# A change to a kernel

A Trainium2 kernel in raw Bass. Each change is traced through the code before it is run; then its result is given, and at the end why.

## The inputs

From the reference program:

~~~python
D_MODEL = 1024
BATCH = 1
SEQ = 256
DEPTH = 2
SB_HEADS = 8
SB_HEAD_DIM = D_MODEL // SB_HEADS
SB_WIDTH = SB_HEADS * SB_HEAD_DIM
SB_BLOCK = 128
S5_WIDTH = D_MODEL // 2
S5_GROUP = 16
S5_GROUPS = S5_WIDTH // S5_GROUP
S5_STATE = 64
S5_DT_MIN = 1e-3
S5_DT_MAX = 1e-1
EVEN_IN = 4 * SB_WIDTH + 2 * S5_WIDTH
EVEN_MIX = SB_WIDTH + S5_WIDTH
GLA_HEADS = 4
GLA_KEY = D_MODEL // 2
GLA_VAL = D_MODEL
GLA_DK = GLA_KEY // GLA_HEADS
GLA_DV = GLA_VAL // GLA_HEADS
GLA_RANK = 16
GLA_TAU = 16.0
GLA_CHUNK = 64
ODD_IN = 2 * GLA_KEY + 2 * GLA_VAL + GLA_RANK
N_EVEN = (DEPTH + 1) // 2
N_ODD = DEPTH // 2
EPS = 1e-6
ATT_PATTERNS = ((128, 1), (512, 4), (2048, 16))
N_ATT_GROUPS = 3
ATT_HEADS_PER_GROUP = 4
ATT_HEAD_DIM = 128
ATT_QKV = N_ATT_GROUPS * ATT_HEADS_PER_GROUP * ATT_HEAD_DIM
ATT_OUT = ATT_HEADS_PER_GROUP * ATT_HEAD_DIM
ATT_BLOCK = 128
RET_HEADS = 4
RET_QK_DIM = D_MODEL // RET_HEADS
RET_V_DIM = D_MODEL // RET_HEADS
RET_QK = RET_HEADS * RET_QK_DIM
def setup_inputs(seed=0):
    out = dict(first_inputs(seed))
    for name, value in second_inputs(seed + 1).items():
        if name != "x":
            out[name + "_2"] = value
    return out
def setup_inputs(seed=0):
    import zlib
    import numpy as np
    out = dict(_drawn_inputs(seed))
    spreads = {}
    factors = {'even_norm_g': 3.888,
     'sb_q_norm_g': 8.0,
     'sb_k_norm_g': 8.0,
     's5_lambda_re': 64.0,
     's5_lambda_im': 38.144,
     's5_log_dt': 39.336,
     's5_b_re': 54.432,
     's5_b_im': 55.984,
     's5_c_re': 54.288,
     's5_c_im': 53.336,
     's5_b_glu': 8.0,
     'odd_norm_g': 2.777,
     'gla_b_gate': 2.793,
     'gla_o_norm_g': 5.865,
     'norm_w_2': 8.0,
     'b_ada_2': 8.0,
     'ret_gn_w_2': 8.0,
     'final_norm_w_2': 32.703}
    for name, (base, spread) in spreads.items():
        noise = np.random.default_rng([zlib.crc32(name.encode()), seed]).standard_normal(out[name].shape)
        drawn = base * np.exp(spread * noise) if base else spread * noise
        out[name] = __import__('jax').numpy.asarray(drawn.astype(out[name].dtype))
    for name, factor in factors.items():
        out[name] = (out[name] * factor).astype(out[name].dtype)
    return out
~~~

## The kernel

This version passes the check below. Parts that the changes do not touch are left out, as marked.

~~~python
import math
from contextlib import ExitStack
import numpy as np
import concourse.bass as bass
from concourse import mybir
F32 = mybir.dt.float32
F32R = mybir.dt.float32r
I32 = mybir.dt.int32
ALU = mybir.AluOpType
ACT = mybir.ActivationFunctionType
AX = mybir.AxisListType.X
P = 128
KP = 2
NRAW, NHL = 5, 3
# ... lines 15 to 28 left out
class Queue:
    def __init__(self, sem):
        self.sem, self.count, self.ops, self.seen = sem, 0, [], {}
    def wait(self, *tokens):
        for tok in tokens:
            if tok is None:
                continue
            if isinstance(tok, (list,)):
                self.wait(*tok)
                continue
            sem, val = tok
            if self.seen.get(id(sem), 0) < val:
                self.seen[id(sem)] = val
                self.ops.append(("w", sem, val))
    def do(self, fn, *after, inc=True):
        self.wait(*after)
        if inc:
            self.count += 1
            self.ops.append(("i", fn, self.sem, 1))
            return (self.sem, self.count)
        self.ops.append(("n", fn))
        return None
    def dma(self, fn, slot, *after):
        self.wait(*after)
        slot[1] += 16
        self.ops.append(("i", fn, slot[0], 16))
        return (slot[0], slot[1])
# ... lines 56 to 65 left out
        self.ap, self.free, self.held = ap, [], False
def program(nc, t, out):
    ctx = ExitStack()
    with ctx:
        def sb(name, shape, dt=F32):
            return ctx.enter_context(nc.sbuf_tensor(name, shape, dt))
        def sem(name):
            return ctx.enter_context(nc.semaphore(name))
        def slotsem(name):
            return [sem(name), 0]
        X = sb("X", [P, 2, 1024])
        HTh, HTl = sb("HTh", [P, 8, 256], F32R), sb("HTl", [P, 8, 256], F32R)
        YTh, YTl = sb("YTh", [P, 12, 256], F32R), sb("YTl", [P, 12, 256], F32R)
        RAW = sb("RAW", [P, NRAW, KP * 512])
        WH, WL = sb("WH", [P, NHL, KP * 512], F32R), sb("WL", [P, NHL, KP * 512], F32R)
        TK = sb("TK", [P, 2, 2, 512])
        CI = sb("CI", [P, 256])
# ... lines 83 to 85 left out
        AR = sb("AR", [P, ARW])
        IDENT, ONES = CI[:, 0:128], CI[:, 128:256]
        G = [Bank(ctx.enter_context(nc.psum_tensor(f"G{i}", [P, 512], F32))) for i in range(4)]
        B = [Bank(ctx.enter_context(nc.psum_tensor(f"B{i}", [P, 512], F32))) for i in range(4)]
        sp, ac, pe, dv, gp = (Queue(sem(n)) for n in ("q_sp", "q_act", "q_pe", "q_dve", "q_pool"))
        s_raw = [slotsem(f"s_raw{i}") for i in range(NRAW)]
        s_ada = [slotsem(f"s_ada{i}") for i in range(8)]
        s_out = [slotsem(f"s_out{i}") for i in range(2)]
        small = [0]
        def cols(n):
            small[0] += n
            assert small[0] <= 896
            return SM[:, small[0] - n:small[0]]
        class Arena:
            def __init__(self, base=0):
                self.at = base
            def take(self, *dims):
                n = int(np.prod(dims))
                a = AR[:, self.at:self.at + n]
                self.at += n
                assert self.at <= ARW, self.at
                if len(dims) == 2:
                    a = a.rearrange("p (a b) -> p a b", a=dims[0])
                elif len(dims) == 3:
                    a = a.rearrange("p (a b c) -> p a b c", a=dims[0], b=dims[1])
                return a
        def load(dst, src, name):
            return ac.dma(lambda: nc.scalar.dma_start(dst, src), slotsem(name))
        def load_p(dst, src, name):
            return gp.dma(lambda: nc.gpsimd.dma_start(dst, src), slotsem(name))
        def const(name):
            o, w = CONST[name]
            return t["consts"][:, o:o + w]
        def tt(q, e, out_, a, b, op, *after):
            return q.do(lambda: e.tensor_tensor(out_, a, b, op), *after)
        def vtt(out_, a, b, op, *after):
            return tt(dv, nc.vector, out_, a, b, op, *after)
        def pool(fn, *after):
            return gp.do(fn, *after, (gp.sem, gp.count) if gp.count else None)
        def gtt(out_, a, b, op, *after):
            return pool(lambda: nc.gpsimd.tensor_tensor(out_, a, b, op), *after)
# ... lines 127 to 130 left out
        def stt(out_, a, s, b, op0, op1, *after):
            return dv.do(lambda: nc.vector.scalar_tensor_tensor(out=out_, in0=a, scalar=s, in1=b, op0=op0, op1=op1),
                         *after)
        def act(out_, a, f, *after, **kw):
            return ac.do(lambda: nc.scalar.activation(out_, a, f, **kw), *after)
        def mm(out_, l, r, start, stop, *after, inc=False, **kw):
            return pe.do(lambda: nc.tensor.matmul(out_, l, r, start=start, stop=stop, **kw), *after, inc=inc)
        def tr(out_, in_, *after, inc=False):
            return pe.do(lambda: nc.tensor.transpose(out_, in_, IDENT), *after, inc=inc)
        nb = [0]
        def bank():
            nb[0] += 1
            while B[nb[0] % 4].held:
                nb[0] += 1
            return B[nb[0] % 4]
        def everything():
            return [(q.sem, q.count) for q in (ac, pe, dv, gp) if q.count]
        pieces = []
        def block(w, kc, c0, n, start=0, order=None):
# ... lines 150 to 152 left out
        def out_block(w, kc, start=0, order=None):
            order = list(order or range(start, kc, KP))
# ... lines 155 to 163 left out
        GLA_K = (6, 0, 2, 4)
        for _, c0 in L0_ORDER:
# ... lines 166 to 170 left out
        for _, c0, n in L1_ORDER:
            block(WO, 8, c0, n)
        out_block(WOO, 8, order=GLA_K)
# ... lines 174 to 190 left out
        def issue_load(n):
            src, w = pieces[n]
            dst = RAW[:, n % NRAW, 0:KP * w].rearrange("p (c n) -> p c n", c=KP)
# ... lines 194 to 204 left out
        tasks = []
# ... lines 206 to 211 left out
        def finish(g):
            while g in tasks:
                tick()
        at = [0, 0]
        def gemm(hi, lo, k0, kc, ready, epilogue, extra=None, pick=None, banks=None, start=0, final=True,
                 order=None):
            if banks is None:
                banks = [G[2 * (at[1] % 2)], G[2 * (at[1] % 2) + 1]]
                at[1] += 1
            n0 = at[0]
            w = pieces[n0][1]
            done = [None, None]
            if extra is not None:
                for b in banks:
                    extra(b, w)
            order = order or range(start, kc, KP)
            for i_, k_ in enumerate(order):
                n = n0 + i_
                for m in range(n, n + AHEAD + 1):
                    issue_split(m)
                for kk in range(KP):
                    k = k_ + kk
                    while ready[k] is None:
                        tick()
                    h_, l_ = (hi, lo) if pick is None else pick[k]
                    wh = WH[:, n % NHL, kk * w:(kk + 1) * w]
                    wl = WL[:, n % NHL, kk * w:(kk + 1) * w]
                    begin = k == order[0] and start == 0
                    first, last = begin and extra is None, k == order[-1] + KP - 1 and final
                    for ti, b in enumerate(banks):
                        o = b.ap[:, 0:w]
                        xh = h_[:, k0 + k, 128 * ti:128 * ti + 128]
                        xl = l_[:, k0 + k, 128 * ti:128 * ti + 128]
                        mm(o, xh, wh, first, False, split[n], ready[k], b.free if begin else None)
                        mm(o, xl, wh, False, False)
                        tok = mm(o, xh, wl, False, last, inc=last or (kk == KP - 1 and ti == 1))
                        if last:
                            done[ti] = tok
                        if kk == KP - 1 and ti == 1:
                            used[n] = tok
                    if not last:
                        tick()
            at[0] += len(order)
            if not final:
                return
            for ti, b in enumerate(banks):
                b.free = [epilogue(ti, b.ap[:, 0:w], done[ti])]
            tick()
        def closing(k, ready, pick, banks, epilogues):
            n0 = at[0]
            done = [None, None]
            for m in range(n0, n0 + AHEAD + 1):
                issue_split(m)
            for kk in range(KP):
                while ready[k + kk] is None:
                    tick()
            for ti in range(2):
                for n in range(2):
                    for kk in range(KP):
                        h_, l_ = (YTh, YTl) if pick is None else pick[k + kk]
                        wh, wl = (W[:, (n0 + n) % NHL, kk * 512:(kk + 1) * 512] for W in (WH, WL))
                        o = banks[n][ti].ap[:, :]
                        xh = h_[:, k + kk, 128 * ti:128 * ti + 128]
                        xl = l_[:, k + kk, 128 * ti:128 * ti + 128]
                        mm(o, xh, wh, False, False, split[n0 + n], ready[k + kk])
                        mm(o, xl, wh, False, False)
                        tok_ = mm(o, xh, wl, False, kk == KP - 1, inc=kk == KP - 1)
                    if ti:
                        used[n0 + n] = tok_
                done[ti] = tok_
            at[0] += 2
            for ti in range(2):
                epilogues(ti, [banks[n][ti] for n in range(2)], done[ti])
        def rest(n):
            for _ in range(n):
                yield
# ... lines 288 to 321 left out
        def to_T(src, hi, lo, c, after, free=None, scale=None):
            b = bank()
            for j in range(2):
                for ti in range(2):
                    k = 2 * j + ti
                    tok = tr(b.ap[:, 128 * k:128 * k + 128], src(ti, j), after, b.free if k == 0 else None, inc=k == 3)
            ps = b.ap[:, :].rearrange("p (a b) -> p a b", a=2)
            if scale is None:
                a = act(hi[:, c:c + 2, :], ps, ACT.Copy, tok, free)
                d = vtt(lo[:, c:c + 2, :], ps, hi[:, c:c + 2, :].bitcast(F32), ALU.subtract, a)
                b.free = [a, d]
                return [d, d]
            return from_T(b, tok, hi, lo, c, free, scale)
        def from_T(b, tok, hi, lo, c, free, scale):
            ps = b.ap[:, :].rearrange("p (a b) -> p a b", a=2)
# ... lines 337 to 345 left out
        def copy_T(src, dst, c, after, free=None, scale=None):
# ... lines 347 to 351 left out
            ps = b.ap[:, :].rearrange("p (a b) -> p a b", a=2)
# ... lines 353 to 359 left out
        def norm_in(ss, after, A, Bc=None, wait=None, wait0=None):
# ... lines 361 to 368 left out
            bs = [bank() for _ in range(4)]
            toks = []
            for c in range(0, 8, 2):
                b = bs[c // 2]
                for j in range(2):
                    for ti in range(2):
                        k = 2 * j + ti
                        t_ = tr(b.ap[:, 128 * k:128 * k + 128], hn[:, ti, 128 * (c + j):128 * (c + j) + 128],
                                d[c // 4, ti], b.free if k == 0 else None, wait0, inc=k == 3)
                toks.append(t_)
            TKfree[0] = TKfree[1] = (pe.sem, pe.count)
# ... lines 380 to 382 left out
            if Bc is None:
                for c in range(0, 8, 2):
                    ready += from_T(bs[c // 2], toks[c // 2], HTh, HTl, c, [HTfree[0], wait],
# ... lines 386 to 392 left out
            before = None
            for c in range(0, 8, 2):
                b = bs[c // 2]
                for j in range(2):
                    e = vts(HN32[:, c + j, :], b.ap[:, 256 * j:256 * j + 256], A[:, c + j:c + j + 1],
                            Bc[:, c + j:c + j + 1], ALU.mult, ALU.add, toks[c // 2], wait, HN32free)
# ... lines 399 to 402 left out
                before = h_
# ... lines 404 to 409 left out
        ldx = [sp.dma(lambda ti=ti: nc.sync.dma_start(X[:, ti, :], xv[:, ti, :]), slotsem(f"l_x{ti}")) for ti in range(2)]
        issue_load(0)
        sp.wait(ldx[0])
# ... lines 413 to 424 left out
        gate = AR[:, 0:1024]
# ... lines 426 to 428 left out
        SZB = A0.take(2, 512)
        UT = A0.take(4, 256)
# ... lines 431 to 434 left out
        SV, SG = A0.take(2, 512), A0.take(2, 512)
# ... lines 436 to 450 left out
        BGROW = A0.take(512)[0:1, :]
        ldbg = load_p(BGROW, t["s5_b_glu"], "l_bg")
# ... lines 453 to 470 left out
        def powers():
            pc_, ps_, tk_ = cn, sn, [d_c, d_s]
            out_ = [(pc_, ps_, tk_)]
            for v in range(7):
# ... lines 475 to 479 left out
                tk_ = [gtt(ns_, q1, q1, ALU.add)]
# ... lines 481 to 485 left out
        def table():
# ... lines 487 to 503 left out
            for v in range(7):
                m = 1 << v
                pc_, ps_, tk_ = pw[v]
# ... lines 507 to 524 left out
        ss = cols(2)
        a_ss = [act(YB[ti].rearrange("p a b -> p (a b)"), X[:, ti, :], ACT.Square, ldx[ti], accum_out=ss[:, ti:ti + 1])
                for ti in range(2)]
        ready = norm_in((None, ss), (None, a_ss), co["even_g"], wait=ldp, wait0=ldc)
        tok = {}
        def ep_copy(dst, key, free=None):
            def f(ti, ps, done):
                tok[key] = a = act(dst[:, ti, :], ps, ACT.Copy, done, free)
                return a
            return f
        def ep_silu(dst, key, tmp=None, free=None):
            def f(ti, ps, done):
                a = act(dst[:, ti, :], ps, ACT.Tanh, done, free, scale=0.5)
                tok[key] = a = stt(dst[:, ti, :], dst[:, ti, :], 1.0, ps, ALU.add, ALU.mult, a)
                return a
            return f
        def head_norm(dst, c, gcol, key):
            state = {}
            def f(ti, ps, done):
                if ti == 0:
                    state["ps"] = ps
                    state["sq"] = cols(8)
                    state["slot"] = tkn[0] % 2
                    tkn[0] += 1
                slot = state["slot"]
                tkv = TK[:, slot, ti, :]
                a = act(tkv, ps, ACT.Square, done, TKfree[slot])
                a = dv.do(lambda: nc.vector.reduce_sum(state["sq"][:, 4 * ti:4 * ti + 4],
                                                       tkv.rearrange("p (h d) -> p h d", h=4), AX), a)
                state[ti] = a
                if ti == 0:
                    return a
                r, a = rstd(state["sq"], 8, 1.0 / 128, [state[0], state[1]])
                for tj, pj in ((0, state["ps"]), (1, ps)):
                    a = vtt(TK[:, slot, tj, :].rearrange("p (h d) -> p h d", h=4),
                            pj.rearrange("p (h d) -> p h d", h=4),
                            r[:, 4 * tj:4 * tj + 4].unsqueeze(2).to_broadcast([P, 4, 128]), ALU.mult, a)
                state["a"] = a
                def later():
                    yield from rest(4)
                    for c2 in range(2):
                        tok[key] = copy_T(lambda t_, j: TK[:, slot, t_, 128 * (2 * c2 + j):128 * (2 * c2 + j) + 128],
                                          dst, c + 2 * c2, a, scale=gcol)
                        yield
                    TKfree[slot] = (pe.sem, pe.count)
                g = later()
                tasks.append(g)
                pend.append(g)
                return a
# ... lines 574 to 578 left out
        def gemm0(hi, lo, k0, kc, ready, ep, **kw):
            banks = [G[2 * (at[1] % 2)], G[2 * (at[1] % 2) + 1]]
# ... lines 581 to 625 left out
        def s5():
# ... lines 627 to 630 left out
            TKfree[slot] = (pe.sem, pe.count)
# ... lines 632 to 634 left out
            yb = None
# ... lines 636 to 653 left out
            def stage2(i):
# ... lines 655 to 667 left out
                f = stt(x[:, 3:4], gr, P128s[:, i:i + 1], x[:, 1:2], ALU.mult, ALU.add, f)
# ... lines 669 to 672 left out
            def stage3(i):
                s = i % 2
                g4 = SG[:, s, :].rearrange("p (a l) -> p a l", a=4)
                a = gtt(SA2[:, 0, :].rearrange("p (a l) -> p a l", a=4), g4,
                        TC[:, i, :].unsqueeze(1).to_broadcast([P, 4, 128]), ALU.mult, gt_[i], cp_t)
                b = gtt(SB2[:, 0, :].rearrange("p (a l) -> p a l", a=4), g4,
                        TS[:, i, :].unsqueeze(1).to_broadcast([P, 4, 128]), ALU.mult)
                gfree[s] = [a, b]
                c1 = gtt(SH[:, 0, 0:256], SA2[:, 0, 0:256], SB2[:, 0, 256:512], ALU.subtract, a, b, ht.get(i - 1))
                c2 = gtt(SH[:, 0, 256:512], SA2[:, 0, 256:512], SB2[:, 0, 0:256], ALU.add)
                ht[i] = [c1, c2]
            def stage4(i):
                nonlocal yb
                j, q = i // 4, i % 4
                if q == 0:
                    yb = bank()
                    yb.held = True
                o_ = yb.ap[32 * q:32 * q + 32, 0:256]
                mm(o_, CP[:, 0, i, :], SH[:, 0, 0:256], True, False, ht[i], cp_t, yb.free)
                tok_ = mm(o_, CP[:, 1, i, :], SH[:, 0, 256:512], False, True, inc=True)
                ht[i] = [tok_]
                if q == 3:
                    a = stt(UT[:, j, :], UT[:, j, :], co["s5_d"][:, j:j + 1], yb.ap[:, 0:256], ALU.mult, ALU.add, tok_)
                    yb.free = [a]
                    yb.held = False
                    return a
            for i in range(19):
                if i < 16:
                    stage1(i)
                yield
                if 3 <= i:
                    r = stage4(i - 3)
                    if r is not None:
                        yt = r
                if 2 <= i < 18:
                    stage3(i - 2)
                yield
# ... lines 710 to 716 stand in the diff
            a, d = [None, None], [None, None]
            parts_ = [slice(0, 512), slice(512, 1024)]
            for i, c in enumerate(parts_):
                a[i] = act(s2[:, c], y[:, c], ACT.Square, yt, gfree)
                a[i] = vts(s2[:, c], s2[:, c], 0.044715, 1.0, ALU.mult, ALU.add, a[i])
                a[i] = vtt(s2[:, c], s2[:, c], y[:, c], ALU.mult, a[i])
                yield
            for i, c in enumerate(parts_):
                a[i] = act(s2[:, c], s2[:, c], ACT.Tanh, a[i], scale=math.sqrt(2 / math.pi))
                yield
            for i, c in enumerate(parts_):
                a[i] = stt(s2[:, c], s2[:, c], 1.0, y[:, c], ALU.add, ALU.mult, a[i])
                a[i] = vts(y[:, c], s2[:, c], 0.5, None, ALU.mult, None, a[i])
                yield
            for i in range(2):
                yh, yl = (W[:, 8 + 2 * i:10 + 2 * i, :] for W in (YTh, YTl))
                b = act(yh, UT[:, 2 * i:2 * i + 2, :], ACT.Copy, a[i])
                d[i] = vtt(yl, UT[:, 2 * i:2 * i + 2, :], yh.bitcast(F32), ALU.subtract, b)
            tok["yg"] = d
            tok["ygf"] = a
            yield
        def stick(b4):
# ... lines 739 to 742 left out
            for h in hs4:
                bk = bank()
                q, k = QT[:, 4 * b4 + h, :], KT[:, 4 * b4 + h, :]
                mm(bk.ap[:, 0:256], k[:, 0:128], q[:, :], True, True, tok[f"q{b4}"], tok[f"k{b4}"], bk.free)
                w = mm(bk.ap[:, 256:384], k[:, 128:256], q[:, 128:256], True, True, inc=True)
# ... lines 748 to 757 left out
            ac.do(lambda: nc.scalar.preload_act_table_set("natural_log_exp_and_others"), inc=False)
# ... lines 759 to 780 left out
            bs = [bank(), bank()]
            for h in hs4:
                v = V0[:, :, 512 * b4 + 128 * h:512 * b4 + 128 * h + 128]
                c = slice(128 * h, 128 * h + 128)
                w0 = mm(bs[0].ap[:, c], Z[:, h, 0:128], v[:, 0, :], True, True, a, tok[f"v{b4}"], bs[0].free,
                        inc=h == 3)
# ... lines 787 to 794 left out
        def stick_out(b4):
            y = YB[b4][:, :, :]
            z = SZA[:, :, 512 * b4:512 * b4 + 512]
            for ti in range(2):
                a = stt(y[:, ti, :], z[:, ti, :], 0.5, y[:, ti, :], ALU.mult, ALU.mult, tok[f"o{b4}"], tok[f"za{b4}"])
            yield from rest(6)
            for c in range(0, 4, 2):
                tok[f"yt{b4}_{c}"] = to_T(lambda ti, j: y[:, ti, 128 * (c + j):128 * (c + j) + 128],
                                          YTh, YTl, 4 * b4 + c, a)
                yield
# ... lines 805 to 807 left out
        tasks.append(g_tab)
        gemm(HTh, HTl, 0, 8, ready, ep_copy(TK[:, u_slot], "u", free=TKfree))
        def state_space():
            while g_tab in tasks:
                yield
            yield from g_set
            yield from s5()
        g_s5 = state_space()
        tasks.append(g_s5)
        gemm0(HTh, HTl, 0, 8, ready, head_norm(QT, 0, gqs[:, 0:1], "q0"))
        gemm0(HTh, HTl, 0, 8, ready, head_norm(KT, 0, co["sb_k_g"], "k0"))
        gemm(HTh, HTl, 0, 8, ready, ep_copy(V0[:, :, 0:512], "v0"))
        flush()
        g_st0 = stick(0)
        tasks.append(g_st0)
        gemm0(HTh, HTl, 0, 8, ready, head_norm(QT, 4, gqs[:, 0:1], "q1"))
        gemm0(HTh, HTl, 0, 8, ready, head_norm(KT, 4, co["sb_k_g"], "k1"))
        gemm(HTh, HTl, 0, 8, ready, ep_copy(V0[:, :, 512:1024], "v1"))
        flush()
        finish(g_st0)
        g_st1 = stick(1)
        tasks.append(g_st1)
        gemm(HTh, HTl, 0, 8, ready, ep_silu(SZA[:, :, 0:512], "za0"))
        g_o0 = stick_out(0)
        tasks.append(g_o0)
        gemm(HTh, HTl, 0, 8, ready, ep_silu(SZA[:, :, 512:1024], "za1"))
        gemm(HTh, HTl, 0, 8, ready, ep_silu(SZB, "zb"))
# ... lines 835 to 946 stand in the diff
            last = 8 // kp - 1
            loads = [(cg, kk) for cg in groups for kk in range(last + 1)]
            lt = {}
            def ld(i):
                if i >= len(loads):
                    return
                cg, kk = loads[i]
                s = 4 * u + ada_n[u] % ring
                ada_n[u] += 1
                dst = ADA[:, s % 4, :].rearrange("p (c n) -> p c n", c=kp)
                src = wv[:, kp * kk:kp * kk + kp, 512 * cg:512 * cg + 512]
                if on_vector:
                    tk_ = sp.dma(lambda: nc.sync.dma_start(dst, src), s_ada[s], ada_free[s])
                else:
                    tk_ = gp.dma(lambda: nc.gpsimd.dma_start(dst, src), s_ada[s], ada_free[s])
                lt[i] = (s, tk_)
            for i in range(ring - 1):
                ld(i)
            yield
            for i, (cg, kk) in enumerate(loads):
                ld(i + ring - 1)
                yield
                s, tk_ = lt[i]
                for j in range(kp):
                    k = kp * kk + j
                    w = ADA[:, s % 4, 512 * j:512 * j + 512]
                    ck = cact[:, k:k + 1]
                    if on_vector:
                        if k == 0:
                            a = vts(ACC, w, ck, None, ALU.mult, None, tk_, cact_t, acc_free[u])
                        else:
                            a = stt(ACC, w, ck, ACC, ALU.mult, ALU.add, tk_, acc_t)
                    else:
                        dst = ACC if k == 0 else w
                        a = pool(lambda dst=dst, w=w, ck=ck: nc.gpsimd.tensor_scalar(dst, w, ck, 0.0, ALU.mult, ALU.add),
                                 tk_, cact_t, acc_free[u] if k == 0 else None)
                        if k:
                            a = gtt(ACC, ACC, w, ALU.add, a, acc_t)
                    acc_t = a
                ada_free[s] = a
                yield from rest(pace)
                if kk < last:
                    continue
                yield from rest(3 + pace)
                b = bank()
                if cg < 4:
                    for c in range(4):
                        tk_ = mm(b.ap[:, c:c + 1], ACC[:, 128 * c:128 * c + 128], ONES[:, 0:1], True, True, acc_t, b.free,
                                 inc=c == 3)
                    src = co[f"b_ada{l}"][:, 4 * cg:4 * cg + 4]
                    if cg < 2:
                        a = vtt(Bcols[l][:, 4 * cg:4 * cg + 4], b.ap[:, 0:4], src, ALU.add, tk_)
                    else:
                        d = Acols[l][:, 4 * cg - 8:4 * cg - 4]
                        a = vtt(d, b.ap[:, 0:4], src, ALU.add, tk_)
                        a = stt(d, d, 1.0, co[f"norm_w{l}"][:, 4 * cg - 8:4 * cg - 4], ALU.add, ALU.mult, a)
                    tok.setdefault(f"mod{l}", []).append(a)
                else:
                    tk_ = mm(b.ap[:, :], ONES, ACC, True, True, acc_t, b.free, inc=True)
                    n = cg - 4
                    g = gate_dst[:, 512 * n:512 * n + 512]
                    a = vtt(g, b.ap[:, :], g, ALU.add, tk_, gate_free)
                    tok[f"gate{l}_{n}"] = a
# ... lines 1010 to 1020 stand in the diff
            z = SZ[:, ti, 704:1024]
            b = act(z, ps[:, 0:320], ACT.Tanh, done, scale=0.5)
            d = stt(z, z, 1.0, ps[:, 0:320], ALU.add, ALU.mult, b)
            tok["szr"] = d
            return [a, d]
        def gla_gates():
            yield
            b = bank()
            for ti in range(2):
                w = tr(b.ap[0:16, 128 * ti:128 * ti + 128], R16[:, ti, :], tok[f"r{ti}"], b.free, inc=ti == 1)
            rt = act(RT[0:16, :], b.ap[0:16, 0:256], ACT.Copy, w)
            b.free = [rt]
            yield
            la = []
            for h2 in range(2):
                b = bank()
                for j in range(2):
                    h = 2 * h2 + j
                    w = mm(b.ap[:, 256 * j:256 * j + 256], WGT[0:16, 128 * h:128 * h + 128], RT[0:16, :], True, True, rt,
                           ldwg, b.free, inc=j == 1)
                for j in range(2):
                    h = 2 * h2 + j
                    a = act(LA[:, h, :], b.ap[:, 256 * j:256 * j + 256], ACT.Identity, w,
# ... lines 1044 to 1048 left out
            a = act(f(EG), f(LA), ACT.Abs, la)
            ac.do(lambda: nc.scalar.preload_act_table_set("natural_log_exp_and_others"), inc=False)
            yield
            a = act(f(EG), f(EG), ACT.Exp, a, scale=-1.0)
            yield
            a = act(f(EG), f(EG), ACT.Ln, a, bias=1.0)
            a = stt(f(LA), f(LA), 0.0, f(EG), ALU.min, ALU.subtract, a)
            yield
            g = dv.do(lambda: nc.vector.tensor_tensor_scan(f(EI), f(RES), f(LA), 0.0, ALU.mult, ALU.add), a, ldres)
            ch = lambda x: x[:, :, :].rearrange("p a (c l) -> p (a c) l", l=64)
            gl = ch(EI)[:, :, 63:64].to_broadcast([P, 16, 64])
            d = vtt(ch(ED), gl, ch(EI), ALU.subtract, g)
# ... lines 1061 to 1067 left out
        def qk_T(slot, kind):
            yield from rest(2)
            for c2 in range(2):
# ... lines 1071 to 1077 left out
                ps = b.ap[:, :].rearrange("p (a b) -> p a b", a=2)
# ... lines 1079 to 1088 left out
            TKfree[slot] = (pe.sem, pe.count)
# ... lines 1090 to 1124 left out
        def gla_scores():
            z0 = pool(lambda: nc.gpsimd.memset(ST[:, :, :].rearrange("p a b -> p (a b)"), 0.0), phase)
            st = gs["st"] = []
            for ti in range(2):
                b = bank()
                ls = slice(128 * ti, 128 * ti + 128)
                for h in range(4):
                    w = mm(b.ap[:, 128 * h:128 * h + 128], KI[:, h, ls], QD[:, h, ls], True, True, tok["ki"], tok["qd"],
                           b.free, inc=h == 3)
                a = dv.do(lambda b=b, ti=ti: nc.vector.copy_predicated(ST[:, ti, :], GM.bitcast(I32), b.ap[:, :]),
                          w, z0, ldgm)
# ... lines 1136 to 1138 left out
        def gla():
            prev, st = gs["prev"], gs["st"]
            sq, jk_t = cols(8), None
            for ti in range(2):
                for h2 in range(2):
                    b = bank()
                    for j in range(2):
                        h = 2 * h2 + j
                        o_ = b.ap[:, 256 * j:256 * j + 256]
                        mm(o_, ST[:, ti, 128 * h:128 * h + 128], V1[:, ti, 256 * h:256 * h + 256], True, True, st, b.free,
                           prev, skip_group_check=True)
                        if ti:
                            mm(o_[0:64, :], QD[:, h, 128:192], SS[:, 1, h, :], False, True, skip_group_check=True)
                        w = mm(o_[64:128, :], QD[:, h, 128 * ti + 64:128 * ti + 128], SS[:, 2 * ti, h, :], False, True,
                               inc=j == 1, skip_group_check=True)
                    for j in range(2):
                        c = slice(256 * j, 256 * j + 256)
                        i = 4 * ti + 2 * h2 + j
                        jk_t = act(LA[:, 0, :], b.ap[:, c], ACT.Square, w, jk_t, accum_out=sq[:, i:i + 1])
                    a = act(O1[:, ti, 512 * h2:512 * h2 + 512], b.ap[:, :], ACT.Copy, w)
                    b.free = [a]
                    yield
            r, rt = rstd(sq, 8, 1.0 / 256, a)
            gs["r"] = (r, rt)
        def gla_out():
            r, rt = gs["r"]
            y = {}
            for h in (3, 0, 1, 2):
                if h != 2:
                    while f"sz{int(h == 1)}" not in tok:
                        yield
                    for g in (1, 2) if h == 1 else (h,):
                        for ti in range(2):
# ... lines 1172 to 1178 stand in the diff
                yield
        gr = [None] * 8
        go = cols(2)
        go_t = vts(go, co["gla_o_g"], 0.5, None, ALU.mult, None)
        ac.wait(go_t)
        gemm(HTh, HTl, 0, 8, ready, ep_zr)
        g_gg = gla_gates()
        tasks.append(g_gg)
        def two_z(n):
            return ep_silu(SZ[:, :, 352 * n:352 * n + 352], f"sz{n}")
        sl2 = tkn[0] % 2
        tkn[0] += 1
        gemm(HTh, HTl, 0, 8, ready, ep_copy(TK[:, sl2], "k", free=TKfree))
        finish(g_gg)
        g_k = qk_T(sl2, "k")
        tasks.append(g_k)
        gemm(HTh, HTl, 0, 8, ready, ep_copy(V1[:, :, 0:512], "gv0"))
        finish(g_k)
        g_kk = gla_keys()
        tasks.append(g_kk)
        sl = tkn[0] % 2
        tkn[0] += 1
        gemm(HTh, HTl, 0, 8, ready, ep_copy(TK[:, sl], "q", free=TKfree))
        g_q = qk_T(sl, "q")
        tasks.append(g_q)
        def chain_gla():
            while g_q in tasks or g_kk in tasks:
                yield
            yield from gla_scores()
            while "gv1" not in tok:
                yield
            yield from gla_states()
            yield from gla()
            yield from gla_out()
        g_gla = chain_gla()
        tasks.append(g_gla)
        gemm(HTh, HTl, 0, 8, ready, ep_copy(V1[:, :, 512:1024], "gv1"))
        gemm(HTh, HTl, 0, 8, ready, two_z(0))
        gemm(HTh, HTl, 0, 8, ready, two_z(1))
        HTfree[0] = (pe.sem, pe.count)
        normed = out_proj(8, gr, order=GLA_K)
        YTfree = (pe.sem, pe.count)
# ... lines 1221 to 1241 left out
        phase = everything()
        ac.wait(phase)
# ... lines 1244 to 1259 left out
        def hybrid(l, normed):
# ... lines 1261 to 1265 left out
            ready = norm_in(*normed, Acols[l], Bcols[l], wait=tok[f"mod{l}"])
# ... lines 1267 to 1270 left out
            def move_T(slot, dst, c, key, out_key, free):
# ... lines 1272 to 1277 left out
                TKfree[slot] = (pe.sem, pe.count)
# ... lines 1279 to 1285 left out
            def attention(h):
                nonlocal scfree, ptfree
                bs = [bank() for _ in range(3)]
# ... lines 1289 to 1321 left out
                scfree = [w, (ac.sem, ac.count)]
# ... lines 1323 to 1348 left out
            def att_out():
# ... lines 1350 to 1357 left out
                for c in range(0, 4, 2):
                    rd += to_T(lambda ti, j: ATT[:, ti, 128 * (c + j):128 * (c + j) + 128], YTh, YTl, c, a, free=YTfree,
                               scale=lambda j: co["half"])
# ... lines 1361 to 1363 left out
                def f(ti, ps, done):
                    x = ps.rearrange("p (g d) -> p g d", g=4)
                    a_, b_ = OR[:, 0, 0:512], OR[:, 0, 512:1024]
                    if ti:
                        a_, b_ = OR[:, 1, 0:512], OR[:, 1, 512:1024]
                    cb = CS[:, 0, ti, :].unsqueeze(1).to_broadcast([P, 4, 128])
                    sb2 = CS[:, 1, ti, :].unsqueeze(1).to_broadcast([P, 4, 128])
                    e1 = vtt(a_.rearrange("p (g d) -> p g d", g=4), x, cb, ALU.mult, done, rfree[ti], phase2, rot_t)
                    e2 = vtt(b_.rearrange("p (g d) -> p g d", g=4), x, sb2, ALU.mult)
                    a4 = a_.rearrange("p (h g d) -> p h g d", h=2, g=2)
                    b4 = b_.rearrange("p (h g d) -> p h g d", h=2, g=2)
                    o4 = TK[:, slot, ti, :].rearrange("p (h g d) -> p h g d", h=2, g=2)
                    e = gtt(o4[:, :, 0, :], a4[:, :, 0, :], b4[:, :, 1, :], ALU.subtract, e1, e2, TKfree[slot])
                    rfree[ti] = tok[key] = gtt(o4[:, :, 1, :], a4[:, :, 1, :], b4[:, :, 0, :], ALU.add)
                    return e2
# ... lines 1379 to 1434 left out
            ac.wait(gn_t)
# ... lines 1436 to 1452 left out
            qkfree = (pe.sem, pe.count)
# ... lines 1454 to 1466 left out
                def f(ti, ps, done):
                    tok[key] = a = act(T12[:, ti, :], ps, ACT.Tanh, done, t12free[0], scale=0.5)
                    return a
                return f
            def ep_merge(n, key, add):
                def f(ti, ps, done):
                    m_ = M[:, ti, 512 * n:512 * n + 512]
                    if not add:
                        a = stt(m_, T12[:, ti, :], 1.0, ps, ALU.add, ALU.mult, done, tok[key])
                        t12free[0] = tok[K("m")] = a
                        return a
                    a = stt(T12[:, ti, :], T12[:, ti, :], 1.0, ps, ALU.add, ALU.mult, done, tok[key])
                    t12free[0] = tok[K(f"m{n}")] = vtt(m_, m_, T12[:, ti, :], ALU.add, a)
                    return a
# ... lines 1481 to 1485 left out
            yafree = (pe.sem, pe.count)
            rdy = [None] * 8
# ... lines 1488 to 1495 left out
            for n in range(2):
# ... lines 1497 to 1499 left out
                else:
                    HTfree[0] = (pe.sem, pe.count)
                gemm(YTh, YTl, 4, 8, tok[K("yr")], ep_merge(n, K(f"gr{n}"), True))
                tasks.append(late(n))
            pick = [(YTh, YTl)] * 4 + [(HTh, HTl)] * 4
            G2 = PT[:, 0:1024].rearrange("p (a b) -> p a b", a=2)
            res = out_proj(8, rdy, gated=(T12, G2, [tok[f"gate{l}_0"], tok[f"gate{l}_1"], t12free[0]]), pick=pick)
            YTfree = (pe.sem, pe.count)
            HTfree[0] = (pe.sem, pe.count)
# ... lines 1509 to 1519 left out
        ada_free[4] = ada_free[5] = acc_free[1] = phase
        stash = AR[:, A2.at:A2.at + 1024] if A2.at + 1024 <= ARW else None
        assert stash is not None, A2.at
        ldg1 = ac.dma(lambda: nc.scalar.dma_start(
            stash, t["b_ada_2"][1, 2048:3072].rearrange("(a n) -> a n", a=1).partition_broadcast(P)),
            slotsem("l_g1"), phase)
        g_ada1 = ada(1, ADA2, 2, ADACC2[:, 0, :], stash, ldg1, 1, False, 2, range(6), 1)
        tasks.append(g_ada1)
        normed = hybrid(0, normed)
        finish(g_ada1)
        gate = stash
        normed = hybrid(1, normed)
        phase = everything()
        FW = AR[:, 1024:2048]
        ldfw = ac.dma(lambda: nc.scalar.dma_start(
            FW, t["final_norm_w_2"].rearrange("(a n) -> a n", a=1).partition_broadcast(P)), slotsem("l_fw"), phase)
        ends = []
        r, a = rstd2(*normed[0], 1.0 / 1024, *normed[1])
        for ti in range(2):
# ... lines 1539 to 1541 left out
        sp.wait(ends)
# ... lines 1543 to 1545 left out
        def _(e):
            sp.emit(e)
        @blk.scalar
        def _(e):
            ac.emit(e)
        @blk.tensor
        def _(e):
            pe.emit(e)
        @blk.vector
        def _(e):
            dv.emit(e)
        @blk.gpsimd
        def _(e):
# ... lines 1559 to 1562 left out
def constants():
# ... lines 1564 to 1571 left out
    c["glamask"] = np.tile((p <= f) & (p // 64 == f // 64), (1, 4))
# ... lines 1573 to 1577 left out
        for off, dst in ((0, diag), (128, low)):
# ... lines 1579 to 1633 left out
~~~

## The check

Each version is built for the chip and then run in the instruction-level simulator with its race detector on. The run must end, and the outputs must be finite and agree with the reference within bounds. A version can fail by a data race, a semaphore race, a deadlock, NaN or inf, wrong values, a read of memory that it has not written, or a refusal by the build. The simulator fills memory that was never written with NaN and refuses most reads of bytes that still belong to an earlier tile.

## Change 1, to the kernel above

~~~diff
--- before.py
+++ after.py
@@ -710,7 +710,7 @@
                 if 1 <= i < 17:
                     stage2(i - 1)
                 yield
-                if i < 12:
+                if i < 12 or i > 14:
                     yield
             y = UT[:, :, :].rearrange("p a b -> p (a b)")
             s2 = SG[:, :, :].rearrange("p a b -> p (a b)")
@@ -835,112 +835,15 @@
         HTfree[0] = (pe.sem, pe.count)
         finish(g_o0)
         ready = tok["yt0_0"] + tok["yt0_2"] + [None] * 8
-        def chain1():
-            while g_st1 in tasks:
-                yield
-            yield from stick_out(1)
-            ready[4:8] = tok["yt1_0"] + tok["yt1_2"]
-        tasks.append(chain1())
-        obanks = [[G[2 * ((at[1] + n) % 2)], G[2 * ((at[1] + n) % 2) + 1]] for n in range(2)]
-        gemm(YTh, YTl, 0, 8, ready, None, banks=obanks[0], final=False)
-        finish(g_s5)
-        def bias_row(row, tk_):
-            def f(b, w):
-                mm(b.ap[:, 0:w], ONES[0:1, :], row, True, False, tk_, b.free)
-            return f
-        GY = SV[:, :, :]
-        def ep_glu(ti, ps, done):
-            b = bank()
-            for c in range(4):
-                w = tr(b.ap[:, 128 * c:128 * c + 128], UT[:, c, 128 * ti:128 * ti + 128], tok["ygf"], b.free, inc=c == 3)
-            g = GY[:, ti, :]
-            a = act(g, ps, ACT.Tanh, done, scale=0.5)
-            d = stt(g, g, 1.0, SZB[:, ti, :], ALU.add, ALU.mult, a, tok["zb"])
-            d = stt(g, g, 0.25, b.ap[:, :], ALU.mult, ALU.mult, d, w)
-            b.free = [d]
-            tok["yb"] = d
-            return [a]
-        rdy = [tok["yg"][0]] * 2 + [tok["yg"][1]] * 2
-        gbanks = [bank(), bank()]
-        for b in gbanks:
-            b.held = True
-        gemm(YTh, YTl, 8, 4, rdy, ep_glu, extra=bias_row(BGROW, ldbg), banks=gbanks)
-        for b in gbanks:
-            b.held = False
-        ytfree = (pe.sem, pe.count)
-        def gate_out():
-            yield from rest(3)
-            for c in range(0, 4, 2):
-                ready[8 + c:10 + c] = to_T(lambda ti, j: GY[:, ti, 128 * (c + j):128 * (c + j) + 128], YTh, YTl, 8 + c,
-                                           tok["yb"], free=ytfree)
-                yield
-        tasks.append(gate_out())
-        gemm(YTh, YTl, 0, 8, ready, None, banks=obanks[1], final=False)
-        def residual(gated=None):
-            ss, sq = cols(4), [[], []]
-            def f(ti, bs, done):
-                xs = [X[:, ti, 512 * n:512 * n + 512] for n in range(2)]
-                a = []
-                if gated is not None:
-                    g = [gated[n][:, ti, :] for n in range(2)]
-                    r = [vtt(g[n], bs[n].ap[:, :], gate[:, 512 * n:512 * n + 512], ALU.mult, done, gated[2])
-                         for n in range(2)]
-                    a.append(gtt(xs[0], xs[0], g[0], ALU.add, r[0]))
-                    a.append(vtt(xs[1], xs[1], g[1], ALU.add, r[1]))
-                else:
-                    r = a = [vtt(xs[n], bs[n].ap[:, :], xs[n], ALU.add, done) for n in range(2)]
-                for n in range(2):
-                    bs[n].free = [r[n]]
-                for n in (1, 0) if gated is not None else (0, 1):
-                    i = 2 * n + ti
-                    sq[n].append(act(TK[:, ti, n, :], xs[n], ACT.Square, a[n], accum_out=ss[:, i:i + 1]))
-            if gated is None:
-                return f, ((ss[:, 0:2], ss[:, 2:4]), sq)
-            return f, ((ss[:, 2:4], ss[:, 0:2]), sq[::-1])
-        def out_proj(kc, ready, gated=None, pick=None, order=None):
-            order = list(order or range(0, kc, KP))
-            bs = [[G[2 * ((at[1] + n) % 2)], G[2 * ((at[1] + n) % 2) + 1]] for n in range(2)]
-            for n in range(2):
-                gemm(YTh, YTl, 0, kc, ready, None, pick=pick, order=order[:-1], banks=bs[n], final=False)
-            f, normed = residual(gated)
-            closing(order[-1], ready, pick, bs, f)
-            return normed
-        for n in range(2):
-            gemm(YTh, YTl, 0, 10, ready, None, banks=obanks[n], start=8, final=False)
-        f, normed = residual()
-        closing(10, ready, None, obanks, f)
-        phase = everything()
-        YTfree = (pe.sem, pe.count)
-        A1 = Arena(1024)
-        ADA = [A1.take(3, 512), A1.take(2, 512)]
-        ADACC = A1.take(2, 512)
-        V1 = A1.take(2, 1024)
-        SZ = A1.take(2, 1024)
-        O1 = A1.take(2, 1024)
-        LA, EG, EI, ED = (A1.take(4, 256) for _ in range(4))
-        QD, KI, KDT = (A1.take(4, 256) for _ in range(3))
-        KD = A1.take(2, 512)
-        ST = A1.take(2, 512)
-        SS = A1.take(3, 4, 256)
-        GM = A1.take(512)
-        RES = A1.take(4, 256)
-        R16 = A1.take(2, 16)
-        RT = A1.take(256)
-        WGT = A1.take(512)
-        ac.wait(phase)
-        gp.wait(phase)
-        ldgm = load_p(GM, const("glamask"), "l_gm")
-        ldres = load_p(RES, const("reset"), "l_res")
-        ldwg = load_p(WGT[0:16, :], t["gla_w_gate"][0], "l_wg")
         cact = cols(8)
         a = act(cact, co["c"], ACT.Tanh, scale=0.5)
         a = stt(cact, cact, 1.0, co["c"], ALU.add, ALU.mult, a)
         cact_t = vts(cact, cact, 0.5, None, ALU.mult, None, a)
         Acols = [cols(8) for _ in range(2)]
         Bcols = [cols(8) for _ in range(2)]
-        ada_free = [phase] * 8
+        ada_free = [None] * 8
         ada_n = [0, 0]
-        acc_free = [phase] * 2
+        acc_free = [None] * 2
         s_br = [slotsem("s_br0"), slotsem("s_br1")]
         def ada(l, ADA, ring, ACC, gate_dst, gate_free, kp, on_vector, pace, groups, u):
             wv = t["w_ada_2"][l].rearrange("(c p) n -> p c n", p=P)
@@ -1010,11 +913,120 @@
                 acc_free[u] = tk_
                 b.free = [a]
                 yield
-        ldg0 = load(gate, t["b_ada_2"][0, 2048:3072].rearrange("(a n) -> a n", a=1).partition_broadcast(P), "l_g0")
-        g_ada0 = [ada(0, ADA[u], 3 - u, ADACC[:, u, :], gate, ldg0, 1, u == 0, 1, ((0, 2, 4), (1, 3, 5))[u], u)
-                  for u in range(2)]
+        AH = Arena(2048)
+        ADA = [AH.take(3, 512), AH.take(2, 512)]
+        ADACC = AH.take(2, 512)
+        ldg0 = []
+        def ada0(u):
+            while g_st1 in tasks:
+                yield
+            if not ldg0:
+                before = everything()
+                ada_free[:], acc_free[:] = [before] * 8, [before] * 2
+                ldg0.append(sp.dma(lambda: nc.sync.dma_start(
+                    gate, t["b_ada_2"][0, 2048:3072].rearrange("(a n) -> a n", a=1).partition_broadcast(P)),
+                    slotsem("l_g0"), before))
+            yield from ada(0, ADA[u], 3 - u, ADACC[:, u, :], gate, ldg0, 1, u == 0, 1, ((0, 2, 4), (1, 3, 5))[u], u)
+        g_ada0 = [ada0(u) for u in range(2)]
+        def chain1():
+            while g_st1 in tasks:
+                yield
+            yield from stick_out(1)
+            ready[4:8] = tok["yt1_0"] + tok["yt1_2"]
+        tasks.append(chain1())
+        tasks += g_ada0
+        obanks = [[G[2 * ((at[1] + n) % 2)], G[2 * ((at[1] + n) % 2) + 1]] for n in range(2)]
+        gemm(YTh, YTl, 0, 8, ready, None, banks=obanks[0], final=False)
+        finish(g_s5)
+        def bias_row(row, tk_):
+            def f(b, w):
+                mm(b.ap[:, 0:w], ONES[0:1, :], row, True, False, tk_, b.free)
+            return f
+        GY = SV[:, :, :]
+        def ep_glu(ti, ps, done):
+            b = bank()
+            for c in range(4):
+                w = tr(b.ap[:, 128 * c:128 * c + 128], UT[:, c, 128 * ti:128 * ti + 128], tok["ygf"], b.free, inc=c == 3)
+            g = GY[:, ti, :]
+            a = act(g, ps, ACT.Tanh, done, scale=0.5)
+            d = stt(g, g, 1.0, SZB[:, ti, :], ALU.add, ALU.mult, a, tok["zb"])
+            d = stt(g, g, 0.25, b.ap[:, :], ALU.mult, ALU.mult, d, w)
+            b.free = [d]
+            tok["yb"] = d
+            return [a]
+        rdy = [tok["yg"][0]] * 2 + [tok["yg"][1]] * 2
+        gbanks = [bank(), bank()]
+        for b in gbanks:
+            b.held = True
+        gemm(YTh, YTl, 8, 4, rdy, ep_glu, extra=bias_row(BGROW, ldbg), banks=gbanks)
+        for b in gbanks:
+            b.held = False
+        ytfree = (pe.sem, pe.count)
+        def gate_out():
+            yield from rest(3)
+            for c in range(0, 4, 2):
+                ready[8 + c:10 + c] = to_T(lambda ti, j: GY[:, ti, 128 * (c + j):128 * (c + j) + 128], YTh, YTl, 8 + c,
+                                           tok["yb"], free=ytfree)
+                yield
+        tasks.append(gate_out())
+        gemm(YTh, YTl, 0, 8, ready, None, banks=obanks[1], final=False)
+        def residual(gated=None):
+            ss, sq = cols(4), [[], []]
+            def f(ti, bs, done):
+                xs = [X[:, ti, 512 * n:512 * n + 512] for n in range(2)]
+                a = []
+                if gated is not None:
+                    g = [gated[n][:, ti, :] for n in range(2)]
+                    r = [vtt(g[n], bs[n].ap[:, :], gate[:, 512 * n:512 * n + 512], ALU.mult, done, gated[2])
+                         for n in range(2)]
+                    a.append(gtt(xs[0], xs[0], g[0], ALU.add, r[0]))
+                    a.append(vtt(xs[1], xs[1], g[1], ALU.add, r[1]))
+                else:
+                    r = a = [vtt(xs[n], bs[n].ap[:, :], xs[n], ALU.add, done) for n in range(2)]
+                for n in range(2):
+                    bs[n].free = [r[n]]
+                for n in (1, 0) if gated is not None else (0, 1):
+                    i = 2 * n + ti
+                    sq[n].append(act(TK[:, ti, n, :], xs[n], ACT.Square, a[n], accum_out=ss[:, i:i + 1]))
+            if gated is None:
+                return f, ((ss[:, 0:2], ss[:, 2:4]), sq)
+            return f, ((ss[:, 2:4], ss[:, 0:2]), sq[::-1])
+        def out_proj(kc, ready, gated=None, pick=None, order=None):
+            order = list(order or range(0, kc, KP))
+            bs = [[G[2 * ((at[1] + n) % 2)], G[2 * ((at[1] + n) % 2) + 1]] for n in range(2)]
+            for n in range(2):
+                gemm(YTh, YTl, 0, kc, ready, None, pick=pick, order=order[:-1], banks=bs[n], final=False)
+            f, normed = residual(gated)
+            closing(order[-1], ready, pick, bs, f)
+            return normed
+        for n in range(2):
+            gemm(YTh, YTl, 0, 10, ready, None, banks=obanks[n], start=8, final=False)
+        f, normed = residual()
+        closing(10, ready, None, obanks, f)
+        phase = everything()
+        YTfree = (pe.sem, pe.count)
+        A1 = Arena(1024)
+        GM = A1.take(512)
+        WGT = A1.take(512)
+        assert A1.at == 2048
+        A1 = Arena(AH.at)
+        V1 = A1.take(2, 1024)
+        SZ = A1.take(2, 1024)
+        O1 = A1.take(2, 1024)
+        LA, EG, EI, ED = (A1.take(4, 256) for _ in range(4))
+        QD, KI, KDT = (A1.take(4, 256) for _ in range(3))
+        KD = A1.take(2, 512)
+        ST = A1.take(2, 512)
+        SS = A1.take(3, 4, 256)
+        RES = A1.take(4, 256)
+        R16 = A1.take(2, 16)
+        RT = A1.take(256)
+        ac.wait(phase)
+        gp.wait(phase)
+        ldgm = load_p(GM, const("glamask"), "l_gm")
+        ldres = load_p(RES, const("reset"), "l_res")
+        ldwg = load_p(WGT[0:16, :], t["gla_w_gate"][0], "l_wg")
         ready = norm_in(*normed, co["odd_g"])
-        tasks += g_ada0
         def ep_zr(ti, ps, done):
             a = act(R16[:, ti, :], ps[:, 320:336], ACT.Copy, done)
             tok[f"r{ti}"] = a
@@ -1172,7 +1184,7 @@
                             c = slice(256 * g, 256 * g + 256)
                             y[g] = stt(O1[:, ti, c], O1[:, ti, c], r[:, 4 * ti + g:4 * ti + g + 1], SZ[:, ti, c],
                                        ALU.mult, ALU.mult, rt, tok["szr"], tok["sz0"], tok.get("sz1"))
-                    yield from rest(4 if h == 3 else 1)
+                    yield from rest(4 if h == 3 else 2)
                 a = y[h]
                 gr[2 * h:2 * h + 2] = to_T(lambda ti, j: O1[:, ti, 256 * h + 128 * j:256 * h + 128 * j + 128], YTh, YTl,
                                            2 * h, a, free=YTfree, scale=lambda j: go[:, j:j + 1])
~~~

### Trace

1. Hunks in order.
   - Hunk 1: s5's loop yields once more on trips 15 to 18.
   - Hunk 2 moves `cact`, `Acols`, `Bcols` and `def ada` ahead of layer 0's output projection. The start values of `ada_free` and `acc_free` become None.
   - Hunk 3 adds `AH = Arena(2048)` with ADA and ADACC, and adds `ada0`, which loads `gate` on the SP queue. The tasks join before the first `obanks` gemm. The A1 layout changes: GM and WGT go at 1024, the rest from `AH.at`.
   - Hunk 4: `gla_out` rests 2 instead of 1 for h = 0 and 1.

2. Hunk 1, by hand. At i=11 the extra yield is taken, at 12, 13 and 14 it is not, and at 15 to 18 it is. The stages still run 1, 4, 3, 2 around the same yields. The order across engines here comes from tokens such as `ht[i]`, `gt_[i]` and `yb.free`, which a yield does not alter. `yb.held` is True from q=0 to q=3, so a longer interval cannot hand that bank to another task. Whether stage1 keeps an unheld bank across a yield lies in left-out lines.

3. Hunk 4, by hand. The order is h = 3, 0, 1, 2. `gr[2*h:2*h+2]` is still filled for 6, 0, 2, 4, matching GLA_K. out_proj ticks while `ready[k] is None`, so the delay only adds ticks.

4. Offsets in AH: ADA[0] takes 3*512 = 1536, giving 2048:3584. ADA[1] takes 1024, giving 3584:4608. ADACC takes 1024, giving 4608:5632. Then `A1 = Arena(5632)`.

5. Total of A1. V1, SZ and O1 are 6144. LA, EG, EI and ED are 4096. QD, KI and KDT are 3072. KD and ST are 2048, SS 3072, RES 1024, R16 32, RT 256. The sum is 19744, and 5632 + 19744 = 25376. The old layout was 1024 + 2560 + 1024 + 19744 + 512 + 512 = 25376. The ends agree, so `assert self.at <= ARW` sees the same maximum. GM and WGT take 1024:1536 and 1536:2048, and `A1.at == 2048` holds.

6. Do the early writes land on live layer-0 data? The written ranges are 0:1024 (gate) and 2048:5632. The first writes carry `before = everything()`, snapshotted after `g_st1` has left tasks. That orders them after every counted ACT, PE, DVE and Pool instruction issued so far. It says nothing of accesses issued afterwards. Still live then are, among others, YB[1], SZA's second half, SZB, UT, SV, SG and the s5 tables and scratch.

7. Where are these? SZB and UT are consecutive takes after left-out lines 426 to 428. SZB at 0 or 1024 would be damaged, or push UT onto 2048, so safety needs earlier takes that push SZB to 5632 or beyond. Layer 0 also uses YB (two of 1024), QT and KT (2048 each) and V0 (2048); whether they share columns is not printed. A layout of YB[0] at 0:1024, YB[1] at 1024:2048, then QT and KT up to 6144 would fit the hole left at 1024:2048. The deciding takes are not printed, so this stays open. The hole does match a buffer that `stick_out(1)` still reads, and GM and WGT are loaded there only after `gp.wait(phase)`.

8. Under such a layout, is gate's range dead? YB[0] is last read by `stick_out(0)`, and `finish(g_o0)` precedes the new tasks, so its transposes are inside `before`. Under their own names QT and KT are read only by stick; the last such reader has been issued once `g_st1` is gone. SZA is written by the za0 gemm while `g_st1` runs, so it likely does not share QT or KT in passing code.

9. Do the None start values leak? Both generators block on `while g_st1 in tasks`. The first to proceed runs `ada_free[:], acc_free[:] = [before] * 8, [before] * 2`, a slice assignment that changes the very lists `ada` reads. The second finds `ldg0` non-empty and uses the same values. Nested token lists are unpacked by `Queue.wait`. No None is in use at the first `ld(i)`.

10. Ring trips. For u=0, ring is 3: loads 0 and 1 take slots 0 and 1, load 2 takes slot 2, load 3 takes slot 0 after `ada_free[0]`. The last trips return early by `i >= len(loads)`. For u=1, ring is 2: slots 4, 5, 4, and `s % 4` gives 0, 1. Each reuse waits for the consumer of the preceding fill, which waited for the full 16. The Trainium skill's DMA page wants one semaphore per in-flight buffer, and `s_ada[s]` gives that.

11. The gate load: `ldg0` is a list holding one SP token, filled before `ada` is called. The add `a = vtt(g, b.ap[:, :], g, ALU.add, tk_, gate_free)` waits on it. Layer 0's `residual()` has `gated is None`, so gate is not read there. The semaphore `l_g0` is made once, as before.

12. Operands of the accumulation. The vector chain waits on `acc_t` every trip, which covers the same-engine read after write that the VectorE page warns of. The Pool chain goes through `pool`, which waits on its own last count. Pool touches SBUF only. ACC reuse waits for `acc_free[u] = tk_`, the matmul that read it.

13. PSUM: could the new early `b = bank()` take a bank in use? `gbanks` are held through the glu gemm, leaving two B banks for ep_glu, to_T and ada. In ada, bank, matmul, vtt and `b.free = [a]` come with no yield between. to_T and ep_glu are likewise unbroken. The G banks of `obanks` are not handed out by `bank()`. The two held glu banks are distinct, since `nb` advances for each and no yield intervenes. With s5's `yb` held, three remain; s5 is finished before `gbanks` is taken.

14. Deadlock? Each token names an already issued instruction, so waits only point backwards in build order, even with SP holding both weight loads and ada loads. On the build side, `finish(g_s5)` and the `ready[k]` loops keep ticking. ada0 waits only on `g_st1`, which depends on neither.

15. Moved `cact`: it reads `co["c"]`, and ACT formerly reached it after `ac.wait(phase)`. The loads were awaited through `wait=ldp` in the first norm_in, and ACT has since consumed results downstream of it. Its three operations are chained by tokens. `cols` calls are merely reordered, so the 896 limit sees the same sum.

16. Later use: the `ada_free[4]`, `ada_free[5]` and `acc_free[1]` resets still precede g_ada1. Layer 1's buffers other than GM and WGT start at 5632 and are written after phase, clear of the ADA rings still running. norm_in now comes after the tasks are queued and takes four banks; none is held then, and ada sets each bank's `free` before yielding.

17. Weighing. No printed line shows a fault. The riskiest access is the early DMA into 0:1024 and 2048:4608 while s5 and `stick_out(1)` still run; `while g_st1 in tasks` with `before = everything()` closes it for the stick operands. What remains is the unprinted placement of SZB, UT and SZA, which would give a race or wrong values if it overlapped. The matching layout totals and the preserved hole point to a pass.

Verdict before the run: it passes the check (chance of passing: 77 in 100).

### Result

The version failed with a data race.

~~~text
RaceCondition: Single-core race (core 0)
WRITE(AR) without proper synchronization with prior op WRITE(AR) that updates l_bg to 16, but this WRITE only waited on l_bg >= 0. Both are SDMA packets (numbered per (queue, engine) ring, over the whole run, in the order their producers registered them): prior is packets on SWDGE queue 0 (qPoolDynamic) engines 0,1,2,3,4,5,6,7,8,9,10,11,12,13,14,15 (#6 on engine 0); current is packets on HWDGE queue of SP (qSPDynamicHW) engines 0,1,2,3,4,5,6,7,8,9,10,11,12,13,14,15 (#50 on engine 0): different DMA queues, and nothing but a waited semaphore orders packets across queues. Remedy: wait the earlier [cut]
Prior Instruction I-9813 :  PL DMACopy out=[dt.float32@AR_set+24576:[[25664, 1], [32, 16], [1, 32]]] in=[dt.float32@in_s5_b_glu_set:[[32, 16], [1, 1], [1, 32]]] queue=qPoolDynamic mode=Copy oob_is_err=True cce_op=AluOpType.bypass single_packet=False ant_dge_precooked=False  update:S[l_bg]+=16
Current Instruction I-150 :  SP DMACopy wait:S[q_pool]>=120 out=[dt.float32@AR_set+24448:[[25664, 128], [1, 1024]]] in=[dt.float32@in_b_ada_2_set+2048:[[0, 128], [1, 1024]]] queue=qSPDynamicHW mode=Copy oob_is_err=True cce_op=AluOpType.bypass single_packet=False ant_dge_precooked=True  update:S[l_g0]+=16
~~~

## Trying a fix

The prior write is `ldbg`, filling `BGROW` at columns 24576 to 25088 of partition 0. The current write is the new SP load of `ldg0`, yet its output starts at column 24448, not 0 as in `gate = AR[:, 0:1024]`. `Queue.dma` only stores the lambda; its body runs at emit, after `gate = stash`. So `gate` inside it is the range of `stash`, 24448 to 25472, which covers `BGROW`, and `before` holds no `l_bg` token. `ada` received the old `gate` and would add to columns nobody loaded. The removed `load(gate, ...)` bound the destination as an argument; the lambda in `ada0` set this off. The repair can bind the destination when queued. Waiting on `ldbg` would leave it wrong. No other printed lambda that is stored until emit reads a name rebound before it. The message is cut after its remedy starts.

~~~diff
--- before.py
+++ after.py
@@ -924,5 +924,5 @@
                 before = everything()
                 ada_free[:], acc_free[:] = [before] * 8, [before] * 2
-                ldg0.append(sp.dma(lambda: nc.sync.dma_start(
+                ldg0.append(sp.dma(lambda gate=gate: nc.sync.dma_start(
                     gate, t["b_ada_2"][0, 2048:3072].rearrange("(a n) -> a n", a=1).partition_broadcast(P)),
                     slotsem("l_g0"), before))
~~~

The default argument is evaluated when `ada0` queues the load, long before `gate = stash`, so the DMA writes columns 0 to 1024, clear of `BGROW` at 24576, and `ada` adds to the loaded bias. Counts, waits and space totals stay the same. The remaining risk is a fault hidden so far: the early writes to 0:1024 and 2048:5632 may meet layer-0 buffers whose places are not printed. The matching hole at 1024:2048 makes that unlikely. Chance of passing: 87 in 100.

The patched version passed the check.

The run confirms that binding `gate` when the load is queued cures the fault; the patched version was not run on a chip. The patch adds no wait and keeps all four hunks and the early start of the loads. The forecast's worry about layer-0 buffers rested on left-out lines, and the check found no conflict there. No hunk was run alone, so none is proven by itself. The printed code shows no other place to mend.

## Why change 1 failed

A stored lambda looks up its free names when it is emitted, while a default argument or a call's parameter fixes the operand when the work is queued. The helper's parameter `dst` protected this load before the change. A chip would be harmed too: even if the bias row's load lands first, the late write can replace it before the glu matmul reads it, and the real gate never receives its `b_ada_2` row.

The trace in hindsight. Step 11 went wrong. It quoted the consumer `vtt(g, b.ap[:, :], g, ALU.add, tk_, gate_free)`, whose arguments are fixed at the call, and accepted that the `ldg0` token stood for a write to the same bytes. The load's destination was never resolved, though the later rebinding of `gate`, the argumentless lambda and `sp.emit(e)` were all printed.

Steps 6 and 17 repeat the error by placing that DMA at 0:1024. Step 6 correctly limits `everything()` to ACT, PE, DVE and Pool instructions, but never asks about DMAs still in flight such as `ldbg`. Step 17 then leaves only the placement of SZB, UT and SZA open, and its sentence that no printed line shows a fault is false: the lambda and the rebinding are printed.

Steps 7 and 8 rest on guessed layouts. Their questions are real for the ADA rings, for the add into `gate` and, in the patched version, for this load, and the patched version passed the check with those writes in place. The sums in steps 4 and 5 are right. Step 12 is loose on one point that does no harm: at `k == 0` the vector chain waits on `acc_free[u]` and not on `acc_t`, and it does not read `ACC` there.

To carry over. When a change stores work in a lambda that is emitted later, here in place of a helper call, look for any rebinding of each free name in it between the storing and the emit, here `gate`. Also, if a new DMA relies on an "everything" snapshot, check that pending DMAs on the bytes it touches are covered by the snapshot or ordered by another wait.
